# A change to a kernel

A Trainium2 kernel in raw Bass. Each change is traced through the code before it is run; then its result is given, and at the end why.

## The inputs

From the reference program:

~~~python
D_MODEL = 1024
BATCH = 1
SEQ = 256
DEPTH = 2
CHUNK = 64
Q_BLOCK = 128
PLE_DIM = 256
D_FF = 2816
CONV_DIM = 512
CONV_GROUPS = 8
CONV_K = 3
N_HEADS = 8
NOPE_DIM = 128
ROPE_DIM = 64
V_DIM = 128
Q_LORA = 384
KV_LORA = 256
ROPE_THETA = 10000.0
EPS = 1e-6
QK_DIM = NOPE_DIM + ROPE_DIM
ATTN_SCALE = QK_DIM ** -0.5
IN_SPLITS = (CONV_DIM, CONV_DIM, CONV_DIM, Q_LORA, KV_LORA, ROPE_DIM, D_MODEL, D_MODEL)
IN_COLS = sum(IN_SPLITS)
GLA_HEADS = 4
GLA_DK = D_MODEL // 2 // GLA_HEADS
GLA_DV = D_MODEL // GLA_HEADS
GLA_GATE_RANK = 16
GLA_TAU = 16.0
GLA_CHUNK = 64
NSA_HEADS = 16
NSA_GROUPS = 4
NSA_HPG = NSA_HEADS // NSA_GROUPS
NSA_HEAD_DIM = D_MODEL // NSA_HEADS
CMP_BLOCK = 32
CMP_STRIDE = 16
CMP_HIDDEN = 256
SLC_BLOCK = 64
SLC_TOP_N = 16
WINDOW = 512
ROPE_THETA_2 = 500000.0
ROT_DIM = NSA_HEAD_DIM // 4
N_EXPERTS = 16
N_EXPERT_GROUPS = 4
EXPERTS_PER_GROUP = N_EXPERTS // N_EXPERT_GROUPS
TOP_K = 2
D_FF_EXPERT = D_MODEL // 4
DN_ALPHA = (2 * DEPTH) ** 0.25
def setup_inputs(seed=0):
    out = dict(first_inputs(seed))
    for name, value in second_inputs(seed + 1).items():
        if name != "x":
            out[name + "_2"] = value
    return out
def setup_inputs(seed=0):
    import zlib
    import numpy as np
    out = dict(_drawn_inputs(seed))
    spreads = {}
    factors = {'nsa_cmp_pe_2': 2.721}
    for name, (base, spread) in spreads.items():
        noise = np.random.default_rng([zlib.crc32(name.encode()), seed]).standard_normal(out[name].shape)
        drawn = base * np.exp(spread * noise) if base else spread * noise
        out[name] = __import__('jax').numpy.asarray(drawn.astype(out[name].dtype))
    for name, factor in factors.items():
        out[name] = (out[name] * factor).astype(out[name].dtype)
    return out
~~~

## The kernel

This version passes the check below. Parts that the changes do not touch are left out, as marked.

~~~python
import math
from contextlib import ExitStack, contextmanager
import numpy as np
import concourse.bass as bass
from concourse import mybir
F32 = mybir.dt.float32
F32R = mybir.dt.float32r
BF16 = mybir.dt.bfloat16
I32 = mybir.dt.int32
ALU = mybir.AluOpType
ACT = mybir.ActivationFunctionType
AX = mybir.AxisListType
P = 128
T = 256
TT = T // P
D = 1024
KD = D // P
# ... lines 18 to 26 left out
LOW = 32
# ... lines 28 to 39 left out
SIDE = 256
FF_TRIPS = DFF // SIDE
HB = DFF // P
# ... lines 43 to 46 left out
QUADS = 3
ROWS_OF_QUADS = QUADS * P
# ... lines 49 to 53 left out
UNIT_HALVES = (slice(0, UNIT // 2), slice(UNIT // 2, UNIT))
PI = math.pi
TURN_PARTS = (6.25, 0.03125, 0.0019350051879882812, 2 * PI - 6.25 - 0.03125 - 0.0019350051879882812)
# ... lines 57 to 63 stand in the diff
              earlier=128, more=EG * EG * SPARE, places=2 * EG, spare=SPARE * (EG - 1))
MASK_COLS = 2 * 3 * P
# ... lines 66 to 69 left out
def offsets(widths):
    at, out = 0, {}
    for name, n in widths.items():
        out[name] = (at, n)
        at += n
    return out, at
# ... lines 76 to 84 left out
def constants():
    c = np.zeros((P, CONST_COLS), np.float32)
    def put(name, a):
        o, n = CONST_AT[name]
        c[:, o:o + n] = np.asarray(a, np.float32).reshape(a.shape[0], n)
# ... lines 90 to 115 left out
    seen = end[None, None, :] <= pos[:, :, None]
# ... lines 117 to 124 left out
    more = np.where(g[None, :, None] < g[:, None, None], SLOT * np.arange(1, SPARE + 1)[None, None], 4.0 * T)
    put("more", np.broadcast_to(more.reshape(1, -1), (P, EG * EG * SPARE)))
    put("places", np.broadcast_to(np.concatenate([SLOT * g, SLOT * (EG - 1 - g)])[None], (P, 2 * EG)))
    put("spare", np.broadcast_to(np.repeat(np.arange(SPARE), EG - 1)[None], (P, SPARE * (EG - 1))))
    return c
def rows(w):
    return w.reshape(w.shape[0] // P, P, w.shape[1]).transpose(1, 0, 2)
def unit(w):
    w = rows(w)
    u = np.zeros((P, UNIT), np.float32)
    u[:, :w.shape[1] * w.shape[2]] = w.reshape(P, -1)
    return u
def halves(w):
    return [unit(w[:, c:c + SIDE]) for c in range(0, w.shape[1], SIDE)]
def feed_forward_units(gate, up, down):
    out = []
    for i in range(gate.shape[1] // SIDE):
        s = slice(i * SIDE, (i + 1) * SIDE)
# ... lines 143 to 148 stand in the diff
        def ffn(n):
            gu = a[f"ffn{n}_w_gu"][l]
# ... lines 151 to 153 left out
        b, c, v, q, kv, kr, gc, gm = np.split(w, np.cumsum([CONV, CONV, CONV, QL, KVL, ROPE, D]), axis=1)
        half = ROPE // 2
        units += [unit(q[:, :SIDE]), unit(q[:, SIDE:]), unit(kv),
                  unit(np.concatenate([np.tile(kr[:, :half], (1, 2)), np.tile(kr[:, half:], (1, 2))], 1))]
        units += halves(c) + halves(v) + halves(b) + halves(gc) + halves(gm)
# ... lines 159 to 162 left out
        units += [unit(np.concatenate([r1, r2], 1)), unit(nope[:, :512]), unit(nope[:, 512:])]
        ukv = a["w_ukv"][l].reshape(KVL, NH, NOPE + VD)
        units += [unit(ukv[:, :, :NOPE].reshape(KVL, -1)), unit(ukv[:, :, NOPE:].reshape(KVL, -1))]
        units += [unit(a["w_conv_out"][l][:, :512]), unit(a["w_conv_out"][l][:, 512:])]
        units += halves(a["w_mla_out"][l]) + halves(a["w_o"][l])
        units += ffn(2)
        units += [unit(a["w_ple_proj"][l][:, :512]), unit(a["w_ple_proj"][l][:, 512:])]
        units += halves(a["w_ple_gate"][l])
    w = a["gla_w_in_2"][0]
# ... lines 172 to 178 stand in the diff
    q = q.reshape(D, NHEADS, DH)[:, NSA_HEADS].reshape(D, NHEADS * DH)
    units += [unit(kc), unit(vc)] + halves(q)
    for name in ("nsa_w_cmp_k1_2", "nsa_w_cmp_v1_2"):
        w1 = a[name][0]
        units += [unit(w1[:D]), unit(w1[D:])]
    units += [unit(ks), unit(kw)]
# ... lines 185 to 191 stand in the diff
        return np.concatenate([rows(weights_of(g)).reshape(P, -1) for g in range(EG)], 1)
    sets = []
# ... lines 194 to 199 left out
        for half in range(2):
# ... lines 201 to 203 left out
def small_operands(a):
    s = np.zeros((P, SMALL_COLS), np.float32)
    def put(name, v):
        o, n = SMALL_AT[name]
        s[:v.shape[0], o:o + n] = v.reshape(v.shape[0], n)
# ... lines 209 to 226 left out
    for part in range(0, P, LOW):
# ... lines 228 to 239 left out
class Seen:
    def __init__(self, who, per_trip):
        self.who, self.per_trip, self.count, self.loops = who, per_trip, {}, []
    def more(self, sem, n=1, tag=""):
        key = sem.name + tag
        self.count[key] = self.count.get(key, 0) + n
        return self.at(sem, tag)
    def at(self, sem, tag=""):
        key = sem.name + tag
        value = self.count.get(key, 0)
        for label, trip in self.loops:
            step = self.per_trip.get((self.who, label, key), 0)
            if step:
                value = trip * step + value
        return value
    @contextmanager
    def loop(self, engine, label, trips):
        before = dict(self.count)
# ... lines 258 to 265 left out
def two_blocks(nc, per_trip, stream, expert_sets, consts, masks, smalls, x_in, p_in, pos_in, out):
    n_units = stream.shape[0]
    with ExitStack() as ctx:
        def sb(name, shape, dt=F32):
# ... lines 270 to 277 left out
        x32 = sb("x32", [P, KD, T])
# ... lines 279 to 295 left out
        y_hi, y_lo = y_both[:, 0], y_both[:, 1]
# ... lines 297 to 304 left out
        def psa_of(bank):
            return psa[:, bank, :]
# ... lines 307 to 388 left out
        x_flat = [t[:].rearrange("p k t -> p (k t)") for t in (x_hi, x_lo)]
        one_hot = x_flat[0][:, 0:TT * ROWS_OF_QUADS].rearrange("p (a s) -> p a s", a=TT)
        one_hot_f = one_hot.bitcast(F32)
        one_hot_t = x_flat[1][:, 0:QUADS * T].rearrange("p (q t) -> p q t", q=QUADS)
        slots_x = view(0, KD, ROWS_OF_QUADS)
# ... lines 394 to 401 stand in the diff
        run_banks = [[psd_of(0), psa_of(0), psa_of(1)], [psd_of(1), psd_of(2), psd_of(3)]]
        turn_banks = [psa_of(2)[:, 0:T], psa_of(3)[:, 0:T], psa_of(2)[:, T:2 * T], psa_of(3)[:, T:2 * T]]
        scatter_banks = [psd_of(0), psa_of(0), psa_of(1), psa_of(2)]
        n_tok = x32[:].rearrange("p k t -> p (k t)").rearrange("p (a d) -> p a d", a=TT)
# ... lines 406 to 410 left out
        turn_rest = [psd_of(1), psd_of(2), psd_of(3), psa_of(3)]
# ... lines 412 to 492 left out
        first_normal, second_normal = sem("first_normal"), sem("second_normal")
        turned = sem("turned")
        even_normed, odd_normed = sem("even_normed"), sem("odd_normed")
        token_hi = sem("token_hi")
        tile_out = sem("tile_out")
        logits_out, token_lo = sem("logits_out"), sem("token_lo")
# ... lines 499 to 514 left out
        block = ctx.enter_context(nc.Block())
        def pair(bank):
# ... lines 517 to 526 stand in the diff
            return n_tok[:, tt, 512 * half:512 * half + 512].rearrange("p (a t) -> p a t", a=2)
        def hidden_banks(trip):
# ... lines 529 to 531 left out
        def four(half, acc=psa):
            return acc[:, 2 * half:2 * half + 2, :].rearrange("p a (b t) -> p (a b) t", b=2)
        @block.sync
        def _(sp):
# ... lines 536 to 540 left out
            def fetch(at):
                s = ring[0] % SLOTS
                ring[0] += 1
                for c, landed in zip(UNIT_HALVES, (raw_full[s], raw_rest[s])):
                    sp.wait_ge(lo_done, seen.more(lo_done))
                    sp.dma_start(raw[:, s, c], stream[at, :, c]).then_inc(landed, 16)
            def experts(units_before, layer):
                for n in range(SETS):
# ... lines 549 to 553 left out
                    elif n >= PLACES:
                        sp.wait_ge(set_done, layer * SETS + n - PLACES + 1)
                    sp.dma_start(moe_w[:, EG * place:EG * place + EG, :].rearrange("p g c -> p (g c)"),
                                 expert_sets[layer * SETS + n]).then_inc(set_in[place], 16)
# ... lines 558 to 575 left out
        def _(pool):
# ... lines 577 to 585 left out
            def number_slots():
# ... lines 587 to 595 left out
                        j += n
                ins.then_inc(ids_ready, 1)
# ... lines 598 to 612 stand in the diff
            ins.then_inc(pads_zeroed, 1)
            pool.wait_ge(queries_copied, 1)
# ... lines 615 to 623 left out
            for t in range(2 * NHEADS):
                pool.wait_ge(share_ready, t + 1)
# ... lines 626 to 632 stand in the diff
            seen.more(unit_done, SLOTS, "result")
            ring = [0]
# ... lines 635 to 637 left out
            def split_hi():
# ... lines 639 to 642 left out
                act.activation(w_hi[:, s, UNIT_HALVES[0]], raw[:, s, UNIT_HALVES[0]], ACT.Copy).then_inc(hi_done, 1)
                act.wait_ge(raw_rest[s], seen.more(raw_rest[s], 16))
                act.activation(w_hi[:, s, UNIT_HALVES[1]], raw[:, s, UNIT_HALVES[1]], ACT.Copy).then_inc(hi_done, 1)
            def split_x(pieces, src, hi, to=0):
                for a, b in pieces:
                    act.wait_ge(x32_ready, seen.more(x32_ready))
                    act.activation(hi[:, to + a:to + b, :], src[:, a:b, :], ACT.Copy).then_inc(xh_ready, 1)
            def operand_piece(j, gains, hi):
                act.wait_ge(norm_in, seen.more(norm_in))
                for k in (2 * j, 2 * j + 1):
                    ins = act.activation(hi[:, k, :], h[:, k, :], ACT.Copy, scale=gains[:, k:k + 1])
# ... lines 654 to 666 left out
            def half_squares(half):
                k = slice(4 * half, 4 * half + 4)
# ... lines 669 to 671 left out
            def inverse_root(mean_square, features=D, eps=EPS):
# ... lines 673 to 676 left out
            def token_norm(i, z, banks, split=False):
# ... lines 678 to 680 left out
                act.activation(tok_rstd, tok_rstd, ACT.Exp, scale=-0.5).then_inc(tok_rstd_ready, 1)
                act.wait_ge(shift_ready, seen.more(shift_ready))
                for tt in range(TT):
                    act.activation(normal(tt, 1), z(tt, 1), ACT.Identity, scale=tok_rstd[:, tt:tt + 1],
                                   bias=tok_shift[:, tt:tt + 1]).then_inc(second_normal, 1)
                if i % 2 == 0:
                    act.preload_act_table(ACT.Sigmoid)
                def scale_and_shift(pair_of):
                    act.wait_ge(turned, seen.more(turned, 2))
                    for k in (2 * pair_of, 2 * pair_of + 1):
                        c = i * KD + k
# ... lines 692 to 697 left out
                def high(j):
                    lo, hi = PIECES[j]
                    act.activation(x_hi[:, lo:hi, :], h[:, lo:hi, :], ACT.Copy).then_inc(xh_ready, 1)
# ... lines 701 to 704 left out
                for j in (0, 2):
                    act.wait_ge(even_normed, seen.more(even_normed))
# ... lines 707 to 712 stand in the diff
                step(act.activation(rs, tok_mv[:, tt, 1:2], ACT.Ln, bias=LN_EPS / ALPHA ** 2))
                act.activation(rs, rs, ACT.Exp, scale=-0.5).then_inc(tok_rstd_ready, 1)
                act.wait_ge(shift_ready, seen.more(shift_ready))
# ... lines 716 to 721 stand in the diff
                        c, t0 = i * KD + k, (k % 2) * T + tt * P
                        ins = act.activation(h[:, k, tt * P:tt * P + P], banks[pair_of][:, t0:t0 + P], ACT.Identity,
# ... lines 724 to 738 left out
            def feed_forward(gains, to, ahead=False):
                split_hi()
                inverse_root(psa[:, 3, 0:T])
                act.preload_act_table(ACT.Silu)
                for i in range(FF_TRIPS):
                    acc = hidden_banks(i)
                    act.wait_ge(unit_done, seen.more(unit_done, tag="result"))
                    act.activation(act_gate[:], acc[:, 0:2, T:2 * T], ACT.Copy).then_inc(low_copied, 1)
# ... lines 747 to 750 left out
                    act.activation(side[:, 0, :], acc[:, 2, T:2 * T], ACT.Copy).then_inc(low_copied, 1)
                    act.wait_ge(unit_done, seen.more(unit_done, tag="result"))
                    act.activation(side[:, 1, :], acc[:, 3, T:2 * T], ACT.Copy).then_inc(low_copied, 1)
                    split_hi()
                    act.wait_ge(side_ready, seen.more(side_ready))
                    act.activation(hid_both[:, 2 * i:2 * i + 2, 0, :], side[:], ACT.Copy).then_inc(hid_hi, 1)
                for u in range(FF_TRIPS):
# ... lines 758 to 760 left out
                    for b in LAST_IN_UNIT[u]:
                        if b % 2 == 1:
                            operand_piece(b // 2, gains, to)
# ... lines 764 to 773 stand in the diff
                        act.wait_ge(quad_out, seen.more(quad_out))
# ... lines 775 to 778 left out
                    act.activation(moe_gate[:, q, :], run_banks[e % 2][q][:, 0:SIDE], ACT.Silu).then_inc(moe_silu, 1)
                def hidden_copied(i):
                    act.wait_ge(moe_turned, seen.more(moe_turned))
                    act.activation(hid[:, i // QUADS, i % QUADS, :], turn_banks[i % 4], ACT.Copy).then_inc(moe_hid_copied, 1)
                def out_hi(half):
                    for q in range(QUADS):
# ... lines 785 to 788 left out
                        act.activation(y_h[:, q, 512 * half:512 * half + 512], run_banks[half][q],
                                       ACT.Copy).then_inc(moe_out_hi, 1)
                def copied(n):
# ... lines 792 to 794 left out
                    for i in range(2):
                        act.activation(copies[n % 2][:, 2 * i, :],
                                       moe_w[:, bass.ds(groups[i] + EG * (n % PLACES), 1), :].rearrange("p a c -> p (a c)"),
                                       ACT.Copy).then_inc(act_copied, 1)
# ... lines 799 to 805 stand in the diff
                    c = (2 if last else 0) * KD + k
                    act.activation(slots_x[:, k, :], gather_banks[k][:, 0:ROWS_OF_QUADS], ACT.Identity,
# ... lines 808 to 814 left out
                act.activation(one_hot_t[:, 0:2, :], psa[:, 3, :].rearrange("p (q t) -> p q t", q=2), ACT.Copy)
                act.activation(one_hot_t[:, 2, :], psd[:, 3, 0:T], ACT.Copy).then_inc(one_hot_copied, 1)
# ... lines 817 to 834 left out
            def attention(items, probs, probs_t):
                act.preload_act_table(ACT.Exp)
                for t in range(items + 4):
                    if 0 <= t - 2 < items:
                        act.wait_ge(t_done, seen.more(t_done))
                        act.activation(probs_t[t % 2], psd[:, t % 2, 0:384], ACT.Copy).then_inc(pt_ready, 1)
# ... lines 841 to 848 left out
                    if 0 <= t - 4:
                        i = t - 4
                        act.wait_ge(pv_done, seen.more(pv_done))
                        act.activation(y_hi[:, i, :], psd[:, 2 + i % 2, 0:T], ACT.Copy).then_inc(xh_ready, 1)
# ... lines 853 to 856 left out
            for l in range(DEPTH):
# ... lines 858 to 878 left out
                act.activation(g_conv, g_conv, ACT.Sigmoid).then_inc(act_out, 1)
# ... lines 880 to 882 left out
                act.activation(g_mla, g_mla, ACT.Sigmoid).then_inc(act_out, 1)
                units(1)
                units(2, lambda j: act.activation(q_n[:, 4 * j:4 * j + 4, :], four(j), ACT.Copy).then_inc(act_evac, 1))
                units(1, lambda j: act.activation(keys_n, psd[:].rearrange("p a (b t) -> p (a b) t", b=2),
                                                  ACT.Copy).then_inc(act_evac, 1))
# ... lines 888 to 893 left out
                act.activation(x_hi[:, 6:8, :], p_all[:, bass.ds(l * 2, 2), :], ACT.Copy).then_inc(act_out, 1)
                feed_forward(gain("ple"), y_hi, ahead=True)
                units(2, lambda j: act.activation(g_mla[:, 4 * j:4 * j + 4, :], four(j), ACT.Copy).then_inc(gate_out, 1),
# ... lines 897 to 900 left out
                for j in range(4):
# ... lines 902 to 905 left out
                    act.activation(gj, gj, ACT.Sigmoid).then_inc(gate_out, 1)
# ... lines 907 to 954 left out
            for a in range(2):
# ... lines 956 to 960 left out
                act.activation(by_block(y_hi, a)[:, :, 60:62], pe_both, ACT.Copy).then_inc(xh_ready, 1)
            units(2)
            act.wait_ge(pe_to_act, seen.more(pe_to_act))
            act.activation(nsa_gates, psd[:, 0, 0:96].rearrange("p (a c) -> p a c", a=2),
                           ACT.Sigmoid).then_inc(mix_known, 1)
# ... lines 966 to 990 left out
            act.activation(nsa_pt, four(1, psd), ACT.Copy).then_inc(pt_copied, 1)
            for t in range(0, items + 6, 2):
# ... lines 993 to 998 left out
                if t >= 8 and t % 4 == 0:
                    i = (t - 8) // 4
                    act.wait_ge(o_summed, seen.more(o_summed))
                    act.activation(y_hi[:, i, :], psd[:, 2 + i % 2, 0:T], ACT.Copy).then_inc(xh_ready, 1)
                if 0 <= t - 2 < items:
                    act.wait_ge(t_done, seen.more(t_done))
                    act.activation(nsa_probs_t[:, (t - 2) % 4], psd[:, 0, 0:384], ACT.Copy).then_inc(pt_ready, 1)
# ... lines 1006 to 1011 left out
        def _(dve):
# ... lines 1013 to 1022 left out
            def split_lo():
                s = ring[0] % SLOTS
                ring[0] += 1
                for c in UNIT_HALVES:
                    dve.wait_ge(hi_done, seen.more(hi_done))
                    dve.tensor_tensor(w_lo[:, s, c], raw[:, s, c], w_hi[:, s, c], ALU.subtract).then_inc(lo_done, 1)
            def split_lo_half(half):
                s, c = ring[0] % SLOTS, UNIT_HALVES[half]
                dve.wait_ge(hi_done, seen.more(hi_done))
                dve.tensor_tensor(w_lo[:, s, c], raw[:, s, c], w_hi[:, s, c], ALU.subtract).then_inc(lo_done, 1)
                ring[0] += half
            def split_x(pieces, src, hi, lo, to=0):
                for a, b in pieces:
                    dve.wait_ge(xh_ready, seen.more(xh_ready))
                    dve.tensor_tensor(lo[:, to + a:to + b, :], src[:, a:b, :], hi[:, to + a:to + b, :],
                                      ALU.subtract).then_inc(x_ready, 1)
# ... lines 1039 to 1056 left out
            def token_norm(i, z, banks, chunks, split=False):
# ... lines 1058 to 1064 left out
                for tt in range(TT):
                    dve.tensor_scalar(normal(tt, 0), z(tt, 0), tok_mv[:, tt, 0:1], tok_rstd[:, tt:tt + 1],
                                      ALU.subtract, ALU.mult).then_inc(first_normal, 1)
# ... lines 1068 to 1099 left out
            def feed_forward(gains, to, ahead=False):
# ... lines 1101 to 1103 left out
                for i in range(FF_TRIPS):
# ... lines 1105 to 1120 left out
                    dve.tensor_tensor(hid_both[:, k, 1, :], side[:], hid_both[:, k, 0, :], ALU.subtract).then_inc(hid_ready, 1)
                def output(b):
                    if b < KD - 1:
                        dve.wait_ge(bank_done, seen.more(bank_done))
                    else:
                        dve.wait_ge(unit_done, seen.at(unit_done, "result"))
# ... lines 1127 to 1151 left out
            def attention(items, scale, probs):
                for t in range(items + 5):
                    if 0 <= t - 5:
                        i = t - 5
                        dve.wait_ge(xh_ready, seen.more(xh_ready))
                        dve.tensor_tensor(y_lo[:, i, :], psd[:, 2 + i % 2, 0:T], y_hi[:, i, :],
                                          ALU.subtract).then_inc(o_done, 1)
# ... lines 1159 to 1185 left out
            for l in range(DEPTH):
# ... lines 1187 to 1305 left out
                dve.tensor_tensor(x_lo[:, 6:8, :], p_all[:, bass.ds(l * 2, 2), :], x_hi[:, 6:8, :],
                                  ALU.subtract).then_inc(x_ready, 1)
# ... lines 1308 to 1370 left out
            dve.tensor_tensor(gla_t.rearrange(by_chunk, c=CHUNK),
                              b_c[:, :, CHUNK - 1:CHUNK].broadcast_to([P, n_c, CHUNK]), b_c,
                              ALU.subtract).then_inc(for_act, 1)
# ... lines 1374 to 1438 left out
            split_x(PIECES[0:2], x32, y_hi, y_lo)
            two_heads_normed(1)
            split_x(PIECES[2:4], x32, y_hi, y_lo)
            def tile_norm(tt, z):
# ... lines 1443 to 1447 left out
                                         ALU.mult).then_inc(shift_ready, 1)
# ... lines 1449 to 1454 stand in the diff
                    dve.wait_ge(turned, seen.more(turned))
# ... lines 1456 to 1461 left out
            def projection_norm(i):
# ... lines 1463 to 1465 left out
                for half in range(2):
                    dve.wait_ge(tile_out, seen.more(tile_out))
                    moments_of([(0, psa_of(half))], half)
# ... lines 1469 to 1474 stand in the diff
                tile_norm(1, projected)
# ... lines 1476 to 1478 left out
            def compared(score, n_x):
                def at(t, mine):
                    v = t[:, 0:n_x * EG].rearrange("p (x e) -> p x e", e=EG)
                    v = v.unsqueeze(3) if mine else v.unsqueeze(2)
                    return v.broadcast_to([P, n_x, EG, EG])
                full = slice(0, n_x * EG * EG)
# ... lines 1485 to 1487 left out
                return at(score, False), at(score, True), gt, ge, gt3, ge3, lower
# ... lines 1489 to 1501 left out
                step(dve.tensor_reduce(r_win, unbeaten, AX.X, ALU.min))
# ... lines 1503 to 1516 stand in the diff
                    if i >= QUADS:
                        dve.wait_ge(moe_turned, seen.more(moe_turned))
                    dve.scalar_tensor_tensor(moe_side[:, q, :], moe_gate[:, q, :], slot_gates[:, q, e:e + 1],
                                             run_banks[e % 2][q][:, SIDE:2 * SIDE], ALU.mult, ALU.mult).then_inc(moe_hid, 1)
# ... lines 1521 to 1528 left out
                def out_lo(half):
                    c = slice(512 * half, 512 * half + 512)
                    for q in range(QUADS):
                        dve.wait_ge(moe_out_hi, seen.more(moe_out_hi))
                        dve.tensor_tensor(y_l[:, q, c], run_banks[half][q], y_h[:, q, c].bitcast(F32),
                                          ALU.subtract).then_inc(moe_out_lo, 1)
# ... lines 1535 to 1550 left out
                near, far = (const("places").rearrange("p (n g) -> p n g", n=2)[:, i].unsqueeze(1).broadcast_to([P, TT, EG])
# ... lines 1552 to 1569 left out
                                      ALU.is_equal).then_inc(slots_known, 1)
                step(dve.tensor_tensor(r_upto_tile, const("spare").rearrange("p (d g) -> p d g", g=EG - 1),
# ... lines 1572 to 1578 stand in the diff
                    c = (2 if last else 0) * KD + k
                    dve.tensor_scalar(slots_x[:, k, :], gather_banks[k][:, 0:ROWS_OF_QUADS], small("ln_g")[:, c:c + 1],
# ... lines 1581 to 1597 left out
                dve.tensor_tensor(own_parts[:, :, 1], r_own, own_parts[:, :, 0].bitcast(F32),
                                  ALU.subtract).then_inc(gates_ready, 1)
# ... lines 1600 to 1632 left out
            def block_low(a):
# ... lines 1634 to 1638 left out
                dve.tensor_tensor(by_block(y_lo, a)[:, :, 60:62], pe_both, by_block(y_hi, a)[:, :, 60:62],
                                  ALU.subtract).then_inc(x_ready, 1)
# ... lines 1641 to 1664 left out
            by_head = "p (a h) -> p a h"
# ... lines 1666 to 1717 left out
            dve.tensor_tensor(rows_s, rows_s, top.unsqueeze(2).broadcast_to([P, nrow, 16]),
                              ALU.subtract).then_inc(for_act, 1)
# ... lines 1720 to 1740 left out
            def nsa_scale(t):
                i, branch, side_of = t // 4, t % 4 // 2, t % 2
# ... lines 1743 to 1745 left out
                part = nsa_probs[:, t % 4, 0:P]
                dve.tensor_scalar(part, part, nsa_share[:, t % 4, 0:1], gate, ALU.mult, ALU.mult).then_inc(share_ready, 1)
            for t in range(0, items + 6, 2):
# ... lines 1749 to 1762 left out
                if t >= 8 and t % 4 == 0:
                    i = (t - 8) // 4
                    dve.wait_ge(xh_ready, seen.more(xh_ready))
                    dve.tensor_tensor(y_lo[:, i, :], psd[:, 2 + i % 2, 0:T], y_hi[:, i, :],
                                      ALU.subtract).then_inc(o_done, 1)
# ... lines 1768 to 1772 left out
        def _(pe):
# ... lines 1774 to 1786 left out
            def product(out, w, x, first, last, weights_move=False):
                (wh, wl), (xh, xl) = w, x
                for n, (a, b) in enumerate(((wh, xh), (wh, xl), (wl, xh))):
                    lhs, rhs = (b, a) if weights_move else (a, b)
                    ins = pe.matmul(out, lhs, rhs, start=first and n == 0, stop=last and n == 2,
                                    skip_group_check=True)
                return ins
            def parts(s, a, b):
                return w_hi[:, s, a:b], w_lo[:, s, a:b]
            def by_pieces(s, outs, x, ready):
                for piece in PIECES:
                    pe.wait_ge(ready, seen.more(ready))
# ... lines 1799 to 1804 left out
            def columns(outs, nk, x, k0=0, first_wait=(), ready=x_ready):
                s = take()
                n = len(outs)
                if first_wait == STARTS:
                    by_pieces(s, outs, x, ready)
                    return
                for j, out in enumerate(outs):
                    for k in range(nk):
                        if j == 0 and k in first_wait:
                            pe.wait_ge(ready, seen.more(ready))
# ... lines 1815 to 1820 left out
            x, y = (x_hi, x_lo, x_both), (y_hi, y_lo, y_both)
            def dense(n, nk, blocks, operand, signal=evac, first_wait=(), k0=0, bank=0,
                      acc=psa, ready=x_ready):
                banks = max(1, blocks // 2)
                for j in range(n):
                    settle(4 // banks - 1)
                    b0 = 2 * ((bank + j * banks) % 4)
                    columns([block_of(b0 + i, acc) for i in range(blocks)], nk, operand, k0,
                            first_wait if j == 0 else (), ready)
# ... lines 1830 to 1838 left out
            def keep_warm(n, bank):
                for _ in range(n):
                    pe.matmul(bank, zero[:, 0:P], zero[:], start=True, stop=True, skip_group_check=True)
            def residual(out, tt, ks, first=False):
                for n, k in enumerate(ks):
                    pe.matmul(out[:, n * P:n * P + P], h[:, k, tt * P:tt * P + P], ident,
                              start=first and n == 0, stop=False, is_transpose=True, skip_group_check=True)
            def projected_residual(bank):
                tt, half = bank // 2, bank % 2
# ... lines 1848 to 1857 stand in the diff
                for piece in range(4):
                    half, ready = piece % 2, (first_normal, second_normal)[piece % 2]
                    pe.wait_ge(ready, seen.more(ready))
                    k0 = 4 * half + 2 * (piece // 2)
                    for k in (k0, k0 + 1):
                        c = (k % 2) * T + tt * P
                        ins = pe.transpose(banks[k // 2][:, c:c + P], n_tok[:, tt, k * P:k * P + P], ident)
                        if k % 2 == 1:
                            ins.then_inc(turned, 1)
            def logits(tt):
                w = small("w_router").rearrange("p (k e) -> p k e", k=KD)
                for j, pair_of in enumerate((0, 2, 1, 3)):
                    ready = (even_normed, odd_normed)[j % 2]
                    pe.wait_ge(ready, seen.more(ready))
# ... lines 1872 to 1875 left out
            def out_projection(first_wait=(), ready=x_ready, late_residual=False):
                s = take()
                projected_tile(s, 0, 0, first_wait, ready)
                projected_tile(s, 0, 1).then_inc(unit_done, 1)
# ... lines 1880 to 1886 stand in the diff
                    projected_residual(3)
                for j in range(1, 4):
                    if j == 3:
                        turn_tile(0, turn_psd)
                    projected_tile(places[j - 1], j, 1).then_inc(unit_done, 1)
                logits(0)
                keep_warm(3, turn_psd[3])
                turn_tile(1, turn_psd)
                logits(1).then_inc(logits_out, 1)
            def token_norm(banks):
                keep_warm(12, banks[3])
                for half, ready in enumerate((first_normal, second_normal)):
                    for tt in range(TT):
                        pe.wait_ge(ready, seen.more(ready))
                        for k in range(4 * half, 4 * half + 4):
                            c = (k % 2) * T + tt * P
                            ins = pe.transpose(banks[k // 2][:, c:c + P], n_tok[:, tt, k * P:k * P + P], ident)
                            if tt == 1 and k % 2 == 1:
                                ins.then_inc(turned, 1)
            def feed_forward(operand=x):
                def gate_up(acc, part, waits=()):
                    def high(j, ks):
                        for k in ks:
                            pe.matmul(acc[:, 2 * part + j, :], parts(s, (2 * k + j) * P, (2 * k + j + 1) * P)[0],
                                      operand[2][:, :, k, :], start=k == 0, stop=False, skip_group_check=True)
                    def low(j, ks):
                        for k in ks:
                            ins = pe.matmul(acc[:, 2 * part + j, 0:T], parts(s, (2 * k + j) * P, (2 * k + j + 1) * P)[1],
# ... lines 1915 to 1939 left out
                hid_before = seen.at(hid_ready)
                for u in range(FF_TRIPS):
                    s = take()
                    first, after = PER_UNIT * u, PER_UNIT * u + PER_UNIT
                    for b in range(first // HB, (after - 1) // HB + 1):
                        out = output_bank(b)
                        here = range(max(first, b * HB), min(after, b * HB + HB))
                        for place in here:
                            k, at = place - b * HB, place - first
# ... lines 1949 to 1953 left out
                            pe.matmul(out, parts(s, at * P, at * P + P)[0], hid_both[:, k], start=k == 0, stop=False,
                                      skip_group_check=True)
                        for place in here:
                            k, at = place - b * HB, place - first
                            ins = pe.matmul(out[:, 0:T], parts(s, at * P, at * P + P)[1], hid_both[:, k, 0, :],
# ... lines 1959 to 1964 left out
                seen.more(hid_ready, FF_TRIPS)
# ... lines 1966 to 1972 stand in the diff
                pe.matmul(psa[:, 1, 0:n], tri, r_won, start=True, stop=False, skip_group_check=True)
                pe.matmul(psa[:, 1, EG:n], every, r_won[:, 0:EG], start=False, stop=False, skip_group_check=True)
                for tt in range(TT):
# ... lines 1976 to 1986 stand in the diff
                            ins.then_inc(gathered, 1)
                for half in range(2):
# ... lines 1989 to 1997 stand in the diff
                                       for d in range(QUADS)]
# ... lines 1999 to 2004 left out
                def weights_of(n, q, j, k):
                    place, c = n % PLACES, slice(512 * k, 512 * k + 512)
# ... lines 2007 to 2023 left out
                def gate_up(e, m, behind=None):
# ... lines 2025 to 2028 left out
                    for q in range(QUADS):
                        if e == 0 and m == 0 and q == 2:
                            pe.wait_ge(slots_act, seen.at(slots_act) + 1)
# ... lines 2032 to 2072 left out
                pe.wait_ge(slots_act, seen.at(slots_act) + K_SETS - 1)
                pe.wait_ge(slots_dve, seen.at(slots_dve) + K_SETS - 1)
# ... lines 2075 to 2151 left out
            for l in range(DEPTH):
                feed_forward()
                for j, n in enumerate((2, 1, 2, 1)):
                    dense(1, KD, n, x, first_wait=STARTS if j == 0 else (), bank=j)
# ... lines 2156 to 2182 left out
                dense(1, 4, 4, x, first_wait=(0,), acc=psd)
# ... lines 2184 to 2202 left out
                dense(2, KD, 2, y, signal=None, first_wait=(KD - 2, KD - 1), ready=o_done)
                settle()
                dense(2, KD, 2, y, signal=None, bank=2)
                dense(4, KD, 2, x, signal=None, first_wait=STARTS)
# ... lines 2207 to 2209 left out
                pe.wait_ge(norm_in, seen.at(norm_in) - 2)
                dense(2, 2, 4, x, signal=gate_out, k0=6)
                settle(1)
                for j in range(4):
                    if j == 2:
                        settle()
                    dense(1, KD, 2, y, signal=None, first_wait=STARTS if j == 0 else (), bank=j)
# ... lines 2217 to 2221 left out
            dense(1, KD, 2, x, first_wait=STARTS)
# ... lines 2223 to 2226 left out
            for k in range(KD):
                part = slice(LOW * (k % 4), LOW * (k % 4) + LOW)
# ... lines 2229 to 2317 left out
            def mixing_gates(j):
                ready = (even_normed, odd_normed)[j % 2]
                pe.wait_ge(ready, seen.more(ready))
# ... lines 2321 to 2514 left out
~~~

## The check

Each version is built for the chip and then run in the instruction-level simulator with its race detector on. The run must end, and the outputs must be finite and agree with the reference within bounds. A version can fail by a data race, a semaphore race, a deadlock, NaN or inf, wrong values, a read of memory that it has not written, or a refusal by the build. The simulator fills memory that was never written with NaN and refuses most reads of bytes that still belong to an earlier tile.

## Change 1, to the kernel above

~~~diff
--- before.py
+++ after.py
@@ -57,7 +57,6 @@
 HALVES = [(0, 4), (4, 8)]
 PIECES = [(0, 2), (2, 4), (4, 6), (6, 8)]
 STARTS = (0, 2, 4, 6)
-TOKEN_PARTS = [(half, tt) for half in range(2) for tt in range(2)]
 NSA_HEADS = [8 * (j // 4) + 4 * half + j % 4 for j in range(NHEADS // 2) for half in range(2)]
 CONSTS = dict(ident=128, ones=128, same_chunk=128, rot=128, cosk=256, sink=256,
               cosc=60, sinc=60, cmask=64, any_key=2, inv_freq=1, lower=16,
@@ -143,6 +142,8 @@
         out += [unit(gate[:, s]), unit(up[:, s])]
     by_output = rows(down).reshape(P, HB, KD, P).transpose(0, 2, 1, 3).reshape(P, FF_TRIPS, UNIT)
     return out + [by_output[:, u] for u in range(FF_TRIPS)]
+def quarters(w):
+    return [unit(w[r:r + 512, c:c + 512]) for c in range(0, w.shape[1], 512) for r in range(0, w.shape[0], 512)]
 def weight_stream(a):
     units = []
     for l in range(DEPTH):
@@ -172,7 +173,7 @@
     nk, nv = GH * GDK, GH * GDV
     q, k, v, _, r = np.split(w, np.cumsum([nk, nk, nv, GRANK]), axis=1)
     units += halves(q) + halves(k) + [unit(v[i * SIDE:(i + 1) * SIDE]) for i in range(4)] + halves(r)
-    units += halves(a["gla_w_out_2"][0])
+    units += quarters(a["gla_w_out_2"][0])
     w = a["nsa_w_in_2"][0]
     n = NG * DH
     q, kc, vc, ks, vs, kw, vw, _ = np.split(w, np.cumsum([NHEADS * DH] + [n] * 6), axis=1)
@@ -185,7 +186,7 @@
     vv = np.concatenate([vs, vw], 1)
     units += [unit(vv[:512]), unit(vv[512:])]
     by_head = a["nsa_w_out_2"][0].reshape(NHEADS, DH, D)[NSA_HEADS].reshape(NHEADS * DH, D)
-    units += halves(by_head)
+    units += quarters(by_head)
     return np.stack(units)
 def expert_stream(a):
     def all_groups(weights_of):
@@ -394,8 +395,8 @@
         hid = view(3072, EG, QUADS, 2 * P)
         moe_gate, moe_side = (x32[:].rearrange("p k t -> p (k t)")[:, c:c + QUADS * SIDE].rearrange(
             "p (q c) -> p q c", q=QUADS) for c in (0, QUADS * SIDE))
-        token_h, token_l = (t[:].rearrange("p k t -> p (k t)").rearrange("p (a d) -> p a d", a=TT)
-                            for t in (y_hi, y_lo))
+        token_h, token_l = ((u[:, TT * ROWS_OF_QUADS:TT * ROWS_OF_QUADS + D],
+                             t[:].rearrange("p k t -> p (k t)")[:, 0:D]) for u, t in zip(x_flat, (y_hi, y_lo)))
         y_h, y_l = y_parts[:, 0], y_parts[:, 1]
         token_banks = [psd_of(1), psd_of(2), psd_of(3), psa_of(3)]
         gather_banks = [psd_of(0), psa_of(0), psa_of(1), psa_of(2), psd_of(1), psd_of(2), psd_of(3), psa_of(3)]
@@ -517,10 +518,6 @@
             return psa[:, bank, :].rearrange("p (a t) -> p a t", a=2)
         def projected(tt, half):
             return psa[:, 2 * tt + half, :].rearrange("p (a t) -> p a t", a=2)
-        def projected_block(j, tt):
-            return block_of_bank(psa_of(2 * tt + j // 2), j % 2)
-        def block_of_bank(bank, side_of):
-            return bank[:, side_of * T:side_of * T + T]
         def scattered(tt, half):
             return scatter_banks[2 * half + tt].rearrange("p (a t) -> p a t", a=2)
         def normal(tt, half):
@@ -598,15 +595,8 @@
                 for i, name in enumerate(("earlier", "ones")):
                     ins = pool.tensor_copy(counters[:, i, :], const(name))
                 ins.then_inc(counters_ready, 1)
-            def tokens_lo(layer):
-                for n, (half, tt) in enumerate(TOKEN_PARTS[:3]):
-                    c = slice(512 * half, 512 * half + 512)
-                    pool.wait_ge(token_hi, 4 * layer + n + 1)
-                    pool.tensor_tensor(token_l[:, tt, c], n_tok[:, tt, c], token_h[:, tt, c].bitcast(F32),
-                                       ALU.subtract).then_inc(token_lo, 1)
             pool.wait_ge(arena_free, 1)
             number_slots()
-            tokens_lo(0)
             pool.wait_ge(arena_free, 2)
             for padded in (nsa_hidr, nsa_vc, nsa_kc, nsa_rows, nsa_ks, nsa_kw):
                 ins = pool.memset(padded, 0.0)
@@ -626,7 +616,6 @@
                 part, i, branch = nsa_probs[:, t % 4, P:384], t // 4, t % 4 // 2
                 gate = nsa_gates.rearrange("p a (h r) -> p a h r", r=3)[:, 1, 2 * i + t % 2, 1 + branch:2 + branch]
                 pool.tensor_scalar(part, part, nsa_share[:, t % 4, 1:2], gate, ALU.mult, ALU.mult).then_inc(p_ready, 1)
-            tokens_lo(1)
         @block.scalar
         def _(act):
             seen = Seen("act", per_trip)
@@ -707,6 +696,10 @@
                     high(j)
                     scale_and_shift(j + 1)
                     high(j + 1)
+            def tokens_hi(tt, halves):
+                for half in halves:
+                    c = slice(512 * half, 512 * half + 512)
+                    act.activation(token_h[tt][:, c], n_tok[:, tt, c], ACT.Copy).then_inc(token_hi, 1)
             def tile_norm(i, tt, z, banks):
                 act.wait_ge(moments_known, seen.more(moments_known))
                 rs = tok_rstd[:, tt:tt + 1]
@@ -716,6 +709,10 @@
                 for piece in range(2):
                     act.activation(normal(tt, 1)[:, piece, :], z(tt, 1)[:, piece, :], ACT.Identity, scale=rs,
                                    bias=tok_shift[:, tt:tt + 1]).then_inc(second_normal, 1)
+                if tt == 0:
+                    act.wait_ge(first_normal, seen.more(first_normal, 2))
+                    tokens_hi(0, (1, 0))
+                    seen.more(first_normal, 2)
                 for pair_of in (2, 3):
                     act.wait_ge(turned, seen.more(turned, 2))
                     for k in (2 * pair_of, 2 * pair_of + 1):
@@ -764,10 +761,6 @@
                         if b % 4 == 3:
                             half_squares(b // 4)
             def moe(last):
-                def tokens_hi():
-                    for half, tt in TOKEN_PARTS:
-                        c = slice(512 * half, 512 * half + 512)
-                        act.activation(token_h[:, tt, c], n_tok[:, tt, c], ACT.Copy).then_inc(token_hi, 1)
                 def silu(i):
                     e, q = i // QUADS, i % QUADS
                     if q < QUADS - 1:
@@ -799,7 +792,7 @@
                 before = SETS if last else 0
                 act.wait_ge(logits_out, seen.more(logits_out))
                 act.activation(r_s, psd[:, 0, 0:TT * NE], ACT.Exp, scale=-1.0).then_inc(scores_ready, 1)
-                tokens_hi()
+                tokens_hi(1, (0, 1))
                 act.preload_act_table(ACT.Silu)
                 for k in range(0, KD, 2):
                     act.wait_ge(gathered, seen.more(gathered, 1 if k == 0 else 2))
@@ -1449,6 +1442,12 @@
                 for piece in range(2):
                     dve.tensor_scalar(normal(tt, 0)[:, piece, :], z(tt, 0)[:, piece, :], tok_mv[:, tt, 0:1], rs,
                                       ALU.subtract, ALU.mult).then_inc(first_normal, 1)
+            def tokens_lo(tt, halves):
+                for half in halves:
+                    c = slice(512 * half, 512 * half + 512)
+                    dve.wait_ge(token_hi, seen.more(token_hi))
+                    dve.tensor_tensor(token_l[tt][:, c], n_tok[:, tt, c], token_h[tt][:, c].bitcast(F32),
+                                      ALU.subtract).then_inc(token_lo, 1)
             def tile_turned(i, tt, banks):
                 g, b = small("ln_g"), small("ln_b")
                 for pair_of in (0, 1):
@@ -1469,6 +1468,7 @@
                 tile_norm(0, projected)
                 dve.wait_ge(unit_done, seen.at(unit_done, "result"))
                 moments_of([(1, psa_of(2))], 0)
+                tokens_lo(0, (1, 0))
                 tile_turned(i, 0, turn_psd)
                 dve.wait_ge(unit_done, seen.more(unit_done, 2, "result"))
                 moments_of([(1, psa_of(3))], 1)
@@ -1503,14 +1503,6 @@
             def moe(last):
                 by_token = "p (a e) -> p a e"
                 x_e = "p (x e) -> p x e"
-                def last_token_lo():
-                    half, tt = TOKEN_PARTS[3]
-                    c = slice(512 * half, 512 * half + 512)
-                    dve.wait_ge(token_hi, seen.more(token_hi, 4))
-                    dve.wait_ge(token_lo, seen.more(token_lo, 3))
-                    dve.tensor_tensor(token_l[:, tt, c], n_tok[:, tt, c], token_h[:, tt, c].bitcast(F32),
-                                      ALU.subtract).then_inc(token_lo, 1)
-                    seen.more(token_lo)
                 def hidden(i):
                     e, q = i // QUADS, i % QUADS
                     dve.wait_ge(moe_silu, seen.more(moe_silu))
@@ -1572,7 +1564,7 @@
                                        r_spare[:, 1:EG].unsqueeze(1).broadcast_to([P, SPARE, EG - 1]), ALU.is_ge))
                 step(dve.tensor_reduce(r_group, r_upto_tile, AX.X, ALU.add))
                 dve.tensor_copy(run_group, r_group).then_inc(runs_known, 1)
-                last_token_lo()
+                tokens_lo(1, (0, 1))
                 beats(r_b, TT * NE // EG, r_rank)
                 for k in range(1, KD, 2):
                     dve.wait_ge(gathered, seen.more(gathered, 2))
@@ -1848,10 +1840,12 @@
                 residual(psa_of(bank), tt, range(4 * half, 4 * half + 4), first=True)
             def projected_tile(s, j, tt, first_wait=(), ready=x_ready):
                 t0 = slice(tt * P, tt * P + P)
-                for k in range(KD):
+                half, upper = j // 2, KD // 2 * (j % 2)
+                for n in range(KD // 2):
+                    k = upper + n
                     if k in first_wait:
                         pe.wait_ge(ready, seen.more(ready))
-                    ins = product(projected_block(j, tt), parts(s, k * SIDE, k * SIDE + SIDE),
+                    ins = product(psa_of(2 * tt + half), parts(s, n * 512, n * 512 + 512),
                                   (y_hi[:, k, t0], y_lo[:, k, t0]), False, k == KD - 1, True)
                 return ins
             def turn_tile(tt, banks):
@@ -1880,7 +1874,7 @@
                 places = []
                 for j in range(1, 4):
                     places.append(take())
-                    ins = projected_tile(places[-1], j, 0)
+                    ins = projected_tile(places[-1], j, 0, first_wait if j == 1 else (), ready)
                     if j % 2 == 1:
                         ins.then_inc(tile_out, 1)
                 if late_residual:
@@ -1966,7 +1960,7 @@
                 seen.more(norm_in, 4)
             def moe():
                 tri, every = counters[:, 0, :], counters[:, 1, :]
-                keep_warm(8, psa_of(2))
+                keep_warm(11, psa_of(2))
                 pe.wait_ge(counters_ready, seen.more(counters_ready))
                 pe.wait_ge(group_won, seen.more(group_won))
                 n = TT * EG
@@ -1976,11 +1970,14 @@
                     ins = pe.matmul(psa[:, 1, n:n + EG], every, r_won[:, tt * EG:tt * EG + EG], start=False, stop=tt == 1,
                                     skip_group_check=True)
                 ins.then_inc(ranked, 1)
-                keep_warm(5, psa_of(2))
-                def gather(half, tt, part, parts_known):
-                    pe.wait_ge(parts_known, seen.more(parts_known))
+                keep_warm(8, psa_of(2))
+                his, los = seen.at(token_hi), seen.at(token_lo)
+                seen.more(token_hi, 4)
+                seen.more(token_lo, 4)
+                def gather(half, tt, part, parts_known, known):
+                    pe.wait_ge(parts_known, known + (2 if tt == 0 else 3 + half))
                     for k in range(4 * half, 4 * half + 4):
-                        ins = pe.matmul(gather_banks[k][:, 0:ROWS_OF_QUADS], part[:, tt, k * P:k * P + P],
+                        ins = pe.matmul(gather_banks[k][:, 0:ROWS_OF_QUADS], part[tt][:, k * P:k * P + P],
                                         one_hot[:, tt, :], start=tt == 0 and part is token_h,
                                         stop=tt == 1 and part is token_l, skip_group_check=True)
                         if tt == 1 and part is token_l:
@@ -1989,9 +1986,9 @@
                     for tt in range(TT):
                         if half == 0:
                             pe.wait_ge(slots_known, seen.more(slots_known))
-                        gather(half, tt, token_h, token_hi)
+                        gather(half, tt, token_h, token_hi, his)
                     for tt in range(TT):
-                        gather(half, tt, token_l, token_lo)
+                        gather(half, tt, token_l, token_lo, los)
                     if half == 0:
                         pe.wait_ge(runs_known, seen.more(runs_known))
                         first_group = [pe.value_load(run_group[0:1, d:d + 1], min_val=0, max_val=EG - 1)
~~~

### Trace

1. The hunks, in order.
- `TOKEN_PARTS` goes.
- `quarters` is added. It serves `gla_w_out_2` and `by_head`.
- `token_h` and `token_l` become tuples. Tile 0 takes columns 768..1791 of x_hi or x_lo, and tile 1 takes columns 0..1023 of y_hi or y_lo.
- `projected_block` and `block_of_bank` go.
- Pool loses both `tokens_lo` calls.
- ACT gains `tokens_hi(tt, halves)`. It is called inside `tile_norm` for tile 0, with a `first_normal` wait, and in `moe` for tile 1.
- DVE gains `tokens_lo(0, (1, 0))` in `projection_norm` and `tokens_lo(1, (0, 1))` in `moe`. `last_token_lo` goes.
- PE `projected_tile` writes whole 512-column banks over four k. j = 1 also receives `first_wait`.
- Warm-up counts change, and `gather` waits on explicit bases.

2. Weight units. `quarters` on a 1024 x 1024 matrix gives 2 x 2 = 4 units, the same count as `halves` at 256 columns. Each is `rows` of [512, 512], so 4 x 512 = 2048 columns. The order is (c0,r0), (c0,r512), (c512,r0), (c512,r512). In `projected_tile`, j=0 gives half 0, k 0..3; j=1 gives half 0, k 4..7; j=2 gives half 1, k 0..3; j=3 gives half 1, k 4..7. `n * 512` addresses row block n. The units agree with their use.

3. Is the matmul legal? `weights_move=True` makes y [128,128] stationary and w [128,512] moving. The output is 512 fp32, exactly one bank. The residual opened the bank and `start` is False, so it accumulates. Stop comes at k = 7, in the odd units, which are also the ones that increment `tile_out`.

4. Could the operand waits be lost? With `STARTS`, j=0 waits at k 0 and 2, and j=1 tile 0 at 4 and 6. Tile 1 of j=0 reads only k 0..3, already waited for. The actual `first_wait` of each call is left out, but any k in it is still met once, by tile 0 of j=0 or j=1.

5. Do the new buffers overlap? `one_hot` fills x_hi 0..767 and `one_hot_t` fills x_lo 0..767. The tile 0 tokens occupy 768..1791, within 2048. Tile 1 tokens occupy y_hi and y_lo k 0..3, which the projection reads. `tokens_hi(1, ...)` runs after `logits_out`, which PE raises after every projection matmul. That closes the write-after-read on y_hi, and `token_hi` carries it to DVE for y_lo. Printed lines show no reader of x_hi columns 768 and up during the projection. Earlier aliases are left out.

6. Gather counts. ACT raises `token_hi` twice for tile 0, then twice for tile 1 in half order 0, 1. DVE does the same with `token_lo`. PE waits base+2 for tile 0, base+3 for tile 1 half 0 and base+4 for half 1. Both bases advance by 4 per MoE, so the second has base 4 and waits 6, 7, 8. These match.

7. Deadlock? In `tile_norm`, ACT waits for two DVE increments made after `shift_ready`; DVE makes them without waiting for ACT's tokens. DVE's `tokens_lo(0)` waits only for ACT, whose next wait on `turned` comes after both `token_hi` increments. PE depends on neither for its projections. No cycle appears, and removing Pool's waits only frees Pool.

8. Now ACT's `first_normal` wait. DVE `tile_norm` increments it twice per tile. For i=0, ACT has `seen.more(first_normal, 2)` = 2, then a further `seen.more(first_normal, 2)` = 4 for tile 1. Assuming no earlier use, the first norm matches: the wait is for 2 and DVE reaches 4 over both tiles.

9. What else raises it? DVE `token_norm` does `dve.tensor_scalar(normal(tt, 0), ...).then_inc(first_normal, 1)` for two tiles. PE `token_norm` counts these through `seen.more(ready)`. The indices `i * KD + k`, and `(2 if last else 0) * KD + k` in the MoE, place tile norms at i = 0 and 2 and point to `token_norm` after each MoE. After the first MoE the semaphore therefore stands at 4 + 2 = 6.

10. At i=2 tile 0, ACT waits for 4 + 2 = 6 unless it also counted the two from `token_norm`. The printed ACT `token_norm` lines wait on `shift_ready`, `turned` and `even_normed`, never `first_normal`, and the diff adds no such bookkeeping. Some of its lines are left out. On the printed lines 6 is already met, while 8 is needed. ACT would read `n_tok[:, 0, 0:512]` for half 0 while DVE may still be writing it: both engines start from `shift_ready`, and nothing orders that pair.

11. A second question is half 1. ACT writes `normal(tt, 1)` in two pieces with `.then_inc(second_normal, 1)`, then `tokens_hi(0, (1, 0))` reads `n_tok[:, 0, 512:1024]` on ACT itself. Which line waits for those writes? Only `first_normal` is waited on, and DVE raises it independently of `second_normal`. The Trainium skill's Vector page, "The DRAIN you can't avoid", reports stale same-engine reads without a semaphore, including a ScalarE accumulator output used as the next op's scale, and says the vendor compiler also wants a semaphore there. The kernel wraps `Ln` in `step(...)` before the in-place `Exp` just above. Here no such wait stands, already at i=0.

12. Is DVE's own chain covered? `tokens_lo(0)` reads half 0, which DVE wrote. The matching `token_hi` follows ACT's `first_normal` wait, correct at i=0, so that self-read is ordered there. Half 1 comes through `token_hi` from ACT. For tile 1, `logits_out` follows PE's waits on both normal semaphores, so ACT's later reads are ordered.

13. Weighing. The weight layout, banks, gather counts and queue order hold. Two accesses remain open: ACT's read of its own half 1 at the first tile norm, met on every schedule, and the short `first_normal` count at the second. Both are unordered accesses to x32, so a data race is the expected first failure. The doubt lies in the left-out ACT `token_norm` lines and in how strictly same-engine reads are judged.

Verdict before the run: it fails with a data race (chance of passing: 23 in 100).

### Result

The version failed with a data race.

~~~text
RaceCondition: Single-core race (core 0)
READ(x32) without proper synchronization with prior op WRITE(x32) which is Activation instruction #919, but this READ is only synchronized with Activation instructions through #917.
Prior Instruction I-2419 : ACT Activation out=[dt.float32@x32_set+768:[[2048, 128], [1, 256]]] in=[dt.float32@psa_set+768:[[2048, 128], [1, 256]], dt.float32@stats_set+54:[[64, 128], [1, 1]], dt.float32@stats_set+52:[[64, 128], [1, 1]], 0] func=ActivationFunctionType.Identity  update:S[second_normal]++1
Current Instruction I-2421 : ACT Activation wait:S[first_normal]>=2 out=[dt.float32r@x_both_set+1280:[[4096, 128], [1, 512]]] in=[dt.float32@x32_set+512:[[2048, 128], [1, 512]], 0, 1, 0] func=ActivationFunctionType.Copy  update:S[token_hi]++1
~~~

## Trying a fix

Step 11 found it: I-2421 is `tokens_hi(0, (1, 0))` reading x32+512, half 1. I-2419 is ACT's second `normal(tt, 1)` piece at +768, instruction #919; ACT is synchronized through #917. Waiting for all four `turned` increments also cures step 10's likely short count.

~~~diff
--- before.py
+++ after.py
@@ -710,10 +710,8 @@
                     act.activation(normal(tt, 1)[:, piece, :], z(tt, 1)[:, piece, :], ACT.Identity, scale=rs,
                                    bias=tok_shift[:, tt:tt + 1]).then_inc(second_normal, 1)
-                if tt == 0:
-                    act.wait_ge(first_normal, seen.more(first_normal, 2))
-                    tokens_hi(0, (1, 0))
-                    seen.more(first_normal, 2)
                 for pair_of in (2, 3):
                     act.wait_ge(turned, seen.more(turned, 2))
+                    if tt == 0 and pair_of == 3:
+                        tokens_hi(0, (1, 0))
                     for k in (2 * pair_of, 2 * pair_of + 1):
                         c, t0 = i * KD + k, (k % 2) * T + tt * P
~~~

PE `turn_tile` waits for both pieces of each normal before its four `turned` increments, so ACT's second wait covers both halves at both norms. DVE then waits longer for `token_hi`, but PE's first turn needs nothing DVE issues after `tokens_lo(0)`, so no cycle appears. The `turned` counts stay unchanged. The remaining risk is an earlier, left-out user of x_hi or x_lo columns 768 to 1791, which the first fault could have hidden. Chance of passing: 80 in 100.

The patched version passed the check.

The run confirms that the message's race is gone and no second fault showed; it was not run on a chip. The patch cures the fault but adds more order than needed. The tile 0 copies now also wait for PE's transposes and follow ACT's pair 2 evacuation. PE does not wait for all the pieces before its first `turned` increment: `turn_tile` waits for one more piece before each increment, so only the fourth follows all four pieces, and that is the one ACT's second wait needs. The short `first_normal` count rested on left-out ACT lines; no run tested it alone.

## Why change 1 failed

The deciding rule comes from the message: queue order does not order a same-engine read after a write; the reader's engine needs a wait that covers the writer's completion, directly or through another engine, or an explicit drain between the two. Before the change, all `tokens_hi` followed the `logits_out` wait, which PE raises only after its `turn_tile` has waited on both normal semaphores.

On a chip this pair is unclear. The Trainium skill's Vector page measures stale same-engine reads: a ScalarE accumulator output used as the next `scale`, and a DVE tail copy. Here the reader reaches column 768 only after 256 other elements, which is neither of those measured forms (not run).

The trace in hindsight. The trace's verdict was right. Step 11 decided it: ACT's read of its own half 1 with no wait on `second_normal`, at the first tile norm.

The printed `first_normal>=2` shows that ACT had counted no earlier raise, as in step 8; it does not by itself show that DVE had made none. Steps 9 and 10 rest partly on left-out ACT `token_norm` lines, so the short count, 6 waited for where 8 is needed, stays likely and not shown. No run of the failing version reached it, and the patched version has no `first_normal` wait in `tile_norm` that could be short. Step 5's left-out aliases raised no fault in the patched version's run.

To carry over. When a read moves ahead of a cross-engine wait that used to cover it, list every writer of its bytes, including earlier instructions on the same engine, and find the wait for each. When an engine starts waiting on a semaphore, check that its count includes every raise, from any routine, that can come before the ones it needs; a raise ordered after the wait, or after the raises it counts, may be left out.
